# A change to a kernel

A Trainium2 kernel in Tile for eight cores. Each change is traced through the code before it is run; then its result is given, and at the end why.

## The inputs

From the reference program:

~~~python
D_MODEL = 1024
BATCH = 1
SEQ = 1024
DEPTH = 1
CHUNK = 64
Q_BLOCK = 128
HEAD_DIM = 64
A_HEADS = 4
A_VDIM = 2 * HEAD_DIM
B_HEADS = 8
B_LEFT_CHUNKS = 8
B_BAND = (B_LEFT_CHUNKS + 1) * CHUNK
B_REL_CLIP = 128
C_HEADS = 8
T5_BUCKETS = 32
T5_MAX_DIST = 2048
N_BRANCH = 3
A_QK_W = A_HEADS * 2 * HEAD_DIM
A_V_W = A_HEADS * A_VDIM
B_W = B_HEADS * HEAD_DIM
C_W = C_HEADS * HEAD_DIM
IN_WIDTH = 2 * A_QK_W + A_V_W + 3 * B_W + 3 * C_W + C_HEADS + N_BRANCH * D_MODEL
D_FF = -(-8 * D_MODEL // (3 * 256)) * 256
RMS_EPS = 1e-6
NEG_INF = -1e30
kernel_name = "hybrid_gated_diff_band_forget_block"
_drawn_inputs = setup_float32
def setup_float32(seed: int = 0) -> dict:
    key = jax.random.key(0)
    ks = jax.random.split(key, 20)
    f32 = jnp.float32
    nrm = lambda k, shape, s: jax.random.normal(k, shape, f32) * s
    return {
        "x": nrm(ks[0], (BATCH, SEQ, D_MODEL), 1.0),
        "norm_mix_g": 1.0 + nrm(ks[1], (DEPTH, D_MODEL), 0.05),
        "w_in": nrm(ks[2], (DEPTH, D_MODEL, IN_WIDTH), D_MODEL ** -0.5),
        "b_forget": jax.random.uniform(ks[3], (DEPTH, C_HEADS), f32, 2.0, 6.0),
        "diff_lambda": nrm(ks[4], (DEPTH, 4, HEAD_DIM), 0.1),
        "diff_subln_g": 1.0 + nrm(ks[5], (DEPTH, A_VDIM), 0.05),
        "t5_table": nrm(ks[6], (T5_BUCKETS, A_HEADS), 0.5),
        "b_rel_table": nrm(ks[7], (DEPTH, B_REL_CLIP + CHUNK, B_HEADS), 0.5),
        "w_br_a": nrm(ks[8], (DEPTH, A_V_W, D_MODEL), A_V_W ** -0.5),
        "w_br_b": nrm(ks[9], (DEPTH, B_W, D_MODEL), B_W ** -0.5),
        "w_br_c": nrm(ks[10], (DEPTH, C_W, D_MODEL), C_W ** -0.5),
        "w_out": nrm(ks[11], (DEPTH, D_MODEL, D_MODEL), D_MODEL ** -0.5),
        "norm_ffn_g": 1.0 + nrm(ks[12], (DEPTH, D_MODEL), 0.05),
        "w_gate_up": nrm(ks[13], (DEPTH, D_MODEL, 2 * D_FF), D_MODEL ** -0.5),
        "w_down": nrm(ks[14], (DEPTH, D_FF, D_MODEL), D_FF ** -0.5),
        "final_norm_g": 1.0 + nrm(ks[15], (D_MODEL,), 0.05),
    }
def setup_float32(seed=0):
    import zlib
    import numpy as np
    out = dict(_drawn_inputs(seed))
    spreads = {}
    factors = {'diff_lambda': 50.801}
    for name, (base, spread) in spreads.items():
        noise = np.random.default_rng([zlib.crc32(name.encode()), seed]).standard_normal(out[name].shape)
        drawn = base * np.exp(spread * noise) if base else spread * noise
        out[name] = __import__('jax').numpy.asarray(drawn.astype(out[name].dtype))
    for name, factor in factors.items():
        out[name] = (out[name] * factor).astype(out[name].dtype)
    return out
def setup_inputs():
    return {k: jnp.asarray(v).astype(jnp.bfloat16) for k, v in setup_float32(0).items()}
~~~

## The kernel

This version passes the check below.

~~~python
import numpy as np
import ml_dtypes
import concourse.bass as bass
import concourse.tile as tile
from concourse import mybir
from concourse.kernels.custom_comms.operand import get_peer_info
from concourse.libnrt import PhysicalAddress, logical_to_physical_core_id
F32 = mybir.dt.float32
BF = mybir.dt.bfloat16
ACT = mybir.ActivationFunctionType
OP = mybir.AluOpType
P = 128
S = 1024
D = 1024
DC = 8
NT = 8
DFF = 2816
BIG = 1e30
EPS = 1e-6
ALL8 = ("core_a", "core_b", "hbm")
GROUPS = [list(range(8))]
RING = 13
def input_shard_spec():
    return {
        "x": (None, ALL8, None),
        "t5_table": (None, ("core_a", "core_b")),
        "b_rel_table": (None, None, ALL8),
    }
def root_peers(arm):
    rank = arm.logical % 8
    base = arm.logical - rank
    pas = [
        PhysicalAddress.from_phys(
            logical_to_physical_core_id(base + r, arm.node_id_4, trn_type="TRN2"), node_id=arm.node_id_4
        )
        for r in range(8)
    ]
    return rank, [None] + [get_peer_info(pas[r], pas[0]) for r in range(1, 8)]
def t5_onehot():
    nb = 16
    max_exact = 8
    rel = np.arange(1152) - 1023
    n = np.abs(rel)
    nf = np.maximum(n, 1).astype(np.float32)
    large = max_exact + (
        np.log(nf / np.float32(max_exact)) / np.float32(np.log(2048 / max_exact)) * np.float32(nb - max_exact)
    ).astype(np.int32)
    large = np.minimum(large, nb - 1)
    bucket = np.where(rel > 0, nb, 0) + np.where(n < max_exact, n, large)
    oh = np.zeros((32, 1152), np.float32)
    oh[bucket, np.arange(1152)] = 1.0
    return oh.astype(ml_dtypes.bfloat16)
def kernel(tc, ins, outs):
    nc = tc.nc
    out = outs[0]
    pe, dve, act, pool, sp_ = nc.tensor, nc.vector, nc.scalar, nc.gpsimd, nc.sync
    w_in = ins["w_in"][:, :, :].rearrange("o (k p) c -> p (o k) c", p=P)
    pid_sp = nc.sync.partition_id()
    ident_np = np.eye(P, dtype=np.float32)
    cb = np.zeros((P, 3 * P), np.float32)
    cb[:, 0:P] = ident_np
    cb[:, P:2 * P] = ident_np[::-1]
    cb[:, 2 * P:][np.arange(P)[:, None] < np.arange(P)[None, :]] = BIG
    tri_np = np.triu(np.ones((P, P), np.float32)).view(ml_dtypes.bfloat16)
    cb_d = nc.inline_tensor(np.concatenate([cb.astype(ml_dtypes.bfloat16), tri_np], axis=1), name="cb_c")
    oh_d = nc.inline_tensor(t5_onehot(), name="t5oh_c")
    vrow_d = nc.dram_tensor("vrow", [1, 2048], BF)
    from contextlib import ExitStack
    with ExitStack() as es:
        const = es.enter_context(tc.sbuf_pool(name="const", bufs=1))
        ring = es.enter_context(tc.sbuf_pool(name="ring", bufs=RING))
        ps = es.enter_context(tc.psum_pool(name="ps", bufs=1))
        work = es.enter_context(tc.sbuf_pool(name="work", bufs=2))
        fes = es.enter_context(ExitStack())
        front = fes.enter_context(tc.sbuf_pool(name="front", bufs=1))
        ees = es.enter_context(ExitStack())
        early = ees.enter_context(tc.sbuf_pool(name="early", bufs=1, side="right"))
        def psS(name):
            return ps.tile([P, 1024], F32, name=name, tag="S", bufs=2)
        def psT(name):
            return ps.tile([P, 1024], BF, name=name, tag="T", bufs=2)
        def psG(name):
            return ps.tile([P, 512], F32, name=name, tag="G", bufs=1)
        def psO(name):
            return ps.tile([P, 512], F32, name=name, tag="O", bufs=1)
        cbt = const.tile([P, 5 * P], BF, name="cbt")
        tri = cbt[:, 3 * P:5 * P].bitcast(F32)
        ident, flipi, cmask = cbt[:, 0:P], cbt[:, P:2 * P], cbt[:, 2 * P:3 * P]
        xo = const.tile([P, D], BF, name="xo")
        graw = const.tile([8, P], BF, name="graw")
        grawf = const.tile([8, P], BF, name="grawf")
        wf8 = const.tile([P, DC, 8], BF, name="wf8")
        oh = work.tile([P, 1024], F32, name="oh", tag="sb", bufs=2)[:].bitcast(BF)[0:32, 0:1152]
        t5c = const.tile([32, 1], BF, name="t5c")
        brow = const.tile([1, 192], BF, name="brow")
        gfin = const.tile([P, D], BF, name="gfin")
        bfg = const.tile([P, 8], BF, name="bfg")
        nhalf = const.tile([P, 8], F32, name="nhalf")
        pool.memset(nhalf[:], -0.5)
        mone = const.tile([P, 1], F32, name="mone")
        pool.memset(mone[:], -1.0)
        onesf = const.tile([P, P], F32, name="onesf")
        pool.memset(onesf[:], 1.0)
        qA = front.tile([P, S], BF, name="qA")
        kA = front.tile([P, S], BF, name="kA")
        qB = front.tile([P, S], BF, name="qB")
        qC = front.tile([P, S], BF, name="qC")
        dve.memset(qA[64:128, :], 0.0)
        dve.memset(kA[64:128, :], 0.0)
        dve.memset(qB[64:128, :], 0.0)
        dve.memset(qC[0:64, :], 0.0)
        hTt = early.tile([P, 4, 8, 2, P], BF, name="hT")
        lfr = const.tile([P, 8, 1], F32, name="lfr")
        rA = const.tile([P, 8, 128], BF, name="rA")
        rB = const.tile([P, 8, 64], BF, name="rB")
        rC = const.tile([P, 8, 64], BF, name="rC")
        ces = es.enter_context(ExitStack())
        cc = ces.enter_context(tc.collective(replica_groups=GROUPS, shared_outs=[hTt[:], lfr[:], rA[:], rB[:], rC[:]], sems=8))
        def exchange(k, dst, src, **kw):
            inc = cc.remote_dma_broadcast_einops(dst, src, remote_sem=cc.sems[k], **kw)
            cc.wait_inc(cc.sems[k], inc, acquire=[dst])
        def a2a(k, dst, src):
            exchange(k, dst[:], src[:], rearrange="R P S F -> S P R F")
        warm = const.tile([P, 8], F32, name="warm")
        act.activation(warm[:], onesf[:, 0:8], ACT.Ln)
        nc.sync.dma_start(out=xo[:], in_=ins["x"][:, :, :].rearrange("o t d -> (o t) d"))
        act.dma_start(out=graw[:], in_=ins["norm_mix_g"][:, :].rearrange("o (k p) -> (o k) p", p=P))
        act.dma_start(out=cbt[:], in_=cb_d[:, :])
        act.dma_start(out=bfg[:], in_=ins["b_forget"][:, :].partition_broadcast(P).rearrange("p o h -> p (o h)"))
        act.dma_start(out=wf8[:], in_=w_in[:, :, 4608:4616], allow_slow_non_contiguous=True)
        pool.dma_start(out=t5c[:], in_=ins["t5_table"][:, :])
        pool.dma_start(out=oh, in_=oh_d[:, :])
        pool.dma_start(out=brow[:], in_=ins["b_rel_table"][:, :, :].rearrange("o n h -> o (n h)"))
        wtiles = {}
        wdmas = []
        def sync_after(a, b):
            tc.add_manual_dep(a.ins, b.ins.name,
                              mybir.DependencyInfo(mybir.DependencyClass.Sync, mybir.DependencyReason.DATA),
                              reason="order of transfers")
        def wload(key, shape, src, lag=2):
            t = ring.tile([P, 4096], BF, name=f"w_{key}", tag="w")
            v = t[:, 0:shape[0] * shape[1]].rearrange("p (a b) -> p a b", a=shape[0])
            ins_ = nc.sync.dma_start(out=v, in_=src)
            if not wdmas:
                sync_after(ins_, cc.last_trigger)
            if len(wdmas) >= lag:
                sync_after(ins_, wdmas[-lag])
            wdmas.append(ins_)
            wtiles[key] = v
        wq = early.tile([P, DC, 128], BF, name="wq")
        wk = early.tile([P, DC, 128], BF, name="wk")
        wa = early.tile([P, DC, 128], BF, name="wa")
        wv = early.tile([P, DC, 256], BF, name="wv")
        p64 = pid_sp * 64
        vsrc = (pid_sp // 2) * 128
        def slices(*items):
            return [nc.sync.dma_start(out=dst, in_=w_in[:, :, bass.ds(col, n)], allow_slow_non_contiguous=True)
                    for dst, col, n in items]
        slices((wa[:, :, 0:64], p64, 64), (wa[:, :, 64:128], 512 + p64, 64),
               (wq[:, :, 0:64], 1536 + p64, 64), (wq[:, :, 64:128], 3072 + p64, 64),
               (wk[:, :, 0:64], 2048 + p64, 64), (wk[:, :, 64:128], 3584 + p64, 64))
        vdmas = slices((wv[:, :, 0:128], 1024 + vsrc, 128), (wv[:, :, 128:192], 2560 + p64, 64),
                       (wv[:, :, 192:256], 4096 + p64, 64))
        after_ho = [vdmas[0]]
        dl = const.tile([P, 256], BF, name="dl")
        sg = const.tile([P, 128], BF, name="sg")
        def load_rest():
            for b in range(3):
                if b == 1:
                    nc.sync.dma_start(out=grawf[:], in_=ins["norm_ffn_g"][:, :].rearrange("o (k p) -> (o k) p", p=P))
                    nc.sync.dma_start(out=dl[:], in_=ins["diff_lambda"][:, :, :].rearrange("o a b -> o (a b)").partition_broadcast(P).rearrange("p o h -> p (o h)"))
                    nc.sync.dma_start(out=gfin[:], in_=ins["final_norm_g"][:].unsqueeze(0).partition_broadcast(P).rearrange("p o h -> p (o h)"))
                    nc.sync.dma_start(out=sg[:], in_=ins["diff_subln_g"][:, :].partition_broadcast(P).rearrange("p o h -> p (o h)"))
                for h in range(2):
                    c0 = 4616 + b * 1024 + h * 512
                    wload(f"g{b}{h}", (8, 512), w_in[:, :, c0:c0 + 512])
            for n in ("a", "c", "b"):
                wload(f"br{n}", (4, 1024), ins["w_br_" + n][:, :, :].rearrange("o (k p) c -> p (o k) c", p=P))
            wo_d = ins["w_out"][:, :, :].rearrange("o (k p) c -> p (o k) c", p=P)
            for h in range(2):
                wload(f"out{h}", (8, 512), wo_d[:, :, h * 512:(h + 1) * 512])
            gu_d = ins["w_gate_up"][:, :, :].rearrange("o (k p) c -> p (o k) c", p=P)
            for j in range(6):
                n = 512 if j < 5 else 256
                wload(f"gt{j}", (8, n), gu_d[:, :, j * 512:j * 512 + n])
                wload(f"up{j}", (8, n), gu_d[:, :, DFF + j * 512:DFF + j * 512 + n])
            wd_d = ins["w_down"][:, :, :].rearrange("o (k p) c -> p (o k) c", p=P)
            for j in range(6):
                n = 4 if j < 5 else 2
                wload(f"dn{j}", (n, 1024), wd_d[:, j * 4:j * 4 + n, :])
        s2x = work.tile([P, 2], F32, name="s2x", tag="s2")
        rx = work.tile([P, 1], F32, name="rx", tag="r2")
        junk = work.tile([P, D], BF, name="jkx", tag="pb", bufs=3)
        act.activation(junk[:, 0:512], xo[:, 0:512], ACT.Square, accum_out=s2x[:, 0:1])
        dve.tensor_tensor_reduce(junk[:, 512:], xo[:, 512:], xo[:, 512:], 1.0, 0.0, OP.mult, OP.add, s2x[:, 1:2])
        dve.tensor_scalar(s2x[:, 0:1], s2x[:, 0:1], s2x[:, 1:2], D * EPS, OP.add, OP.add)
        pool.tensor_tensor(rx[:], s2x[:, 0:1], nhalf[:, 0:1], OP.pow)
        gcol = const.tile([P, 16], F32, name="gcol")
        gbf = psO("gps")[:].bitcast(BF)
        pe.transpose(gbf[:, 0:8], graw[:, :], ident[0:8, 0:8])
        hx = work.tile([P, D], BF, name="hx", tag="pt", bufs=3)
        dve.tensor_scalar(hx[:, 0:512], xo[:, 0:512], rx[:], 32.0, OP.mult, OP.mult)
        hsc = dve.tensor_scalar(hx[:, 512:], xo[:, 512:], rx[:], 32.0, OP.mult, OP.mult)
        with tc.issue_after(hsc.ins):
            dve.tensor_copy(gcol[:, 0:8], gbf[:, 0:8])
        ho = const.tile([P, DC, P], BF, name="ho")
        tp = psT("tpx")
        tq = psT("tqx")
        for k in range(8):
            tmm = pe.transpose((tp if k < 4 else tq)[:, (k % 4) * P:(k % 4 + 1) * P], hx[:, k * P:(k + 1) * P], ident)
        for k0 in (0, 2):
            dve.tensor_tensor(ho[:, k0:k0 + 2, :], tp[:, k0 * P:(k0 + 2) * P].rearrange("p (a b) -> p a b", a=2),
                              gcol[:, k0:k0 + 2].unsqueeze(2).to_broadcast([P, 2, P]), OP.mult)
        for k in range(4, 8):
            evh = act.activation(ho[:, k, :], tq[:, (k - 4) * P:(k - 3) * P], ACT.Identity, scale=gcol[:, k:k + 1])
        sync_after(after_ho[0], evh)
        for q in range(4):
            exchange(q, hTt[:, q].rearrange("p r k t -> p r (k t)"),
                     ho[:, 2 * q:2 * q + 2, :].rearrange("p k t -> p (k t)"), repeat="R p f -> S p R f")
        fps = psO("fps")
        for k in range(DC):
            pe.matmul(fps[:, 0:8], ho[:, k, :], wf8[:, k, :], start=(k == 0), stop=(k == DC - 1))
        bff = const.tile([P, 8], F32, name="bff")
        fcol = const.tile([P, 8], F32, name="fcol")
        fab = const.tile([P, 8], F32, name="fab")
        lfs = const.tile([P, 8, 1], F32, name="lfs")
        lfsf = lfs[:].rearrange("p a b -> p (a b)")
        with tc.issue_after(evh.ins):
            with tc.issue_after(hsc.ins):
                dve.tensor_copy(bff[:], bfg[:])
                dve.tensor_tensor(fcol[:], fps[:, 0:8], bff[:], OP.add)
                dve.scalar_tensor_tensor(fab[:], fcol[:], -1.0, fcol[:], OP.mult, OP.max)
                act.activation(fab[:], fab[:], ACT.Exp, scale=-1.0)
                act.activation(fab[:], fab[:], ACT.Ln, bias=1.0)
                act.activation(warm[:], warm[:], ACT.Exp)
                dve.scalar_tensor_tensor(lfsf, fcol[:], 0.0, fab[:], OP.min, OP.subtract)
        a2a(4, lfr, lfs)
        lfv = lfr[:].rearrange("p a b -> p (a b)")
        def hTk(k, r0, rn):
            return hTt[:, k // 2, r0:r0 + rn, k % 2, :]
        flip = [0]
        def evac(dst, src, scale=None):
            flip[0] ^= 1
            if flip[0]:
                if scale is None:
                    act.copy(dst, src)
                else:
                    act.activation(dst, src, ACT.Identity, scale=scale)
            else:
                if scale is None:
                    dve.tensor_copy(dst, src)
                else:
                    dve.tensor_scalar(dst, src, scale, None, OP.mult)
        va = work.tile([P, 1024], BF, name="va", tag="pb", bufs=3)
        vb = work.tile([P, 1024], BF, name="vb", tag="pb", bufs=3)
        vps = psS("vps")
        vps2 = psG("vps2")
        with tc.issue_after(tmm.ins):
            for n0 in (0, 512):
                pe.matmul(vps[0:1, n0:n0 + 512], t5c[:], oh[:, n0:n0 + 512], start=True, stop=True)
        with tc.issue_after(tmm.ins):
            pe.matmul(vps2[0:1, 0:128], t5c[:], oh[:, 1024:1152], start=True, stop=True)
        with tc.issue_after(evh.ins):
            act.activation(va[0:1, :], vps[0:1, :], ACT.Copy, scale=-1.0)
        with tc.issue_after(evh.ins):
            act.activation(vb[0:1, 0:128], vps2[0:1, 0:128], ACT.Copy, scale=-1.0)
        vbb = vb[0:1, 128:896]
        with tc.issue_after(hsc.ins):
            dve.tensor_scalar(vbb[:, 0:511], brow[0:1, 0:1].to_broadcast([1, 511]), -1.0, None, OP.mult)
            dve.tensor_scalar(vbb[:, 511:703], brow[0:1, :], -1.0, None, OP.mult)
            dve.tensor_scalar(vbb[:, 703:768], brow[0:1, 191:192].to_broadcast([1, 65]), -1.0, None, OP.mult)
        nc.sync.dma_start(out=vrow_d[:, 0:1024], in_=va[0:1, :])
        nc.sync.dma_start(out=vrow_d[:, 1024:1920], in_=vb[0:1, 0:896])
        TA = const.tile([P, 1024], BF, name="TA")
        TB = const.tile([P, 640], BF, name="TB")
        vflat = vrow_d[:, :]
        H1 = work.tile([P, 1024], BF, name="H1", tag="pt", bufs=3)
        H2 = work.tile([P, 1024], BF, name="H2", tag="pt", bufs=3)
        nc.sync.dma_start(out=H1[:], in_=bass.AP(vflat.tensor, 0, [[1, P], [1, 1024]]))
        nc.sync.dma_start(out=H2[:, 0:640], in_=bass.AP(vflat.tensor, 1152, [[1, P], [1, 640]]))
        load_rest()
        kBC = front.tile([P, S], BF, name="kBC")
        vv = front.tile([P, NT, 256], BF, name="vv")
        gT = const.tile([P, 3, 8, P], BF, name="gT")
        def gate(b, h):
            pg = psG("pg")
            wt = wtiles[f"g{b}{h}"]
            for c in range(4):
                for k in range(DC):
                    pe.matmul(pg[:, c * P:(c + 1) * P], wt[:, k, c * P:(c + 1) * P], ho[:, k, :],
                              start=(k == 0), stop=(k == DC - 1))
            act.activation(gT[:, b, h * 4:(h + 1) * 4, :], pg[:].rearrange("p (a b) -> p a b", a=4), ACT.Tanh, scale=0.5)
        def sevac(dst, src, scale, eng):
            if eng == 0:
                act.activation(dst, src, ACT.Copy, scale=scale)
            else:
                dve.tensor_scalar(dst, src, scale, None, OP.mult)
        wps = psG("wps")
        for _ in range(5):
            pe.matmul(wps[:], ho[:, 0, :], ho[:, 0:4, :], start=True, stop=True)
        pa = psS("pa")
        pq = psS("pq")
        pk = [psG("pk0"), psO("pk1")]
        HS = [slice(0, 512), slice(512, 1024)]
        for q in range(4):
            for wt_, dst in ((wa, lambda hh: pa[:, HS[hh]]), (wq, lambda hh: pq[:, HS[hh]]), (wk, lambda hh: pk[hh][:])):
                for hh in range(2):
                    for k in range(2 * q, 2 * q + 2):
                        qmm = pe.matmul(dst(hh), wt_[:, k, :], hTk(k, 4 * hh, 4), start=(k == 0), stop=(k == DC - 1))
        dve.tensor_copy(kA[0:64, :], pa[64:128, :])
        act.activation(qA[0:64, :], pa[0:64, :], ACT.Copy, scale=-0.125)
        act.activation(qB[0:64, :], pq[0:64, :], ACT.Copy, scale=-0.125)
        dve.tensor_scalar(qC[64:128, :], pq[64:128, :], -0.125, None, OP.mult)
        act.copy(kBC[:, 0:512], pk[0][:])
        dve.tensor_copy(kBC[:, 512:1024], pk[1][:])
        with tc.issue_after(qmm.ins):
            for n0, eng in ((0, dve.tensor_copy), (512, act.copy)):
                hps = psT("hps")[:].bitcast(F32)
                pe.matmul(hps, flipi, H1[:, n0:n0 + 512], start=True, stop=True)
                eng(TA[:, n0:n0 + 512], hps)
            hpb = psG("hpb")
            pe.matmul(hpb[:], flipi, H2[:, 0:512], start=True, stop=True)
            act.copy(TB[:, 0:512], hpb[:])
            hpc = psO("hpc")
            pe.matmul(hpc[:, 0:128], flipi, H2[:, 512:640], start=True, stop=True)
            dve.tensor_copy(TB[:, 512:640], hpc[:, 0:128])
        dve.memset(TA[0:64, 960:1024], BIG)
        dve.memset(TB[0:64, 576:640], BIG)
        dve.memset(TB[64:128, 0:64], BIG)
        lex = const.tile([P, 8], F32, name="lex")
        dve.tensor_tensor_scan(lex[:], onesf[:, 0:8], lfv, 0.0, OP.mult, OP.add)
        dve.tensor_tensor(lex[:], lex[:], lfv, OP.subtract)
        cbc = front.tile([P, S], F32, name="cbc")
        def make_cbc(hf):
            cps = psG("cps")
            for i in range(4):
                ii = hf * 4 + i
                lr = work.tile([P, P], F32, name="lr", tag="lr")
                dve.tensor_scalar(lr[:], tri, lfv[:, ii:ii + 1], lex[:, ii:ii + 1], OP.mult, OP.add)
                pe.matmul(cps[:, i * P:(i + 1) * P], onesf[:], lr[:], start=True, stop=True)
            act.copy(cbc[:, hf * 512:(hf + 1) * 512], cps[:])
        def pvt(i):
            return psT("pv")[:].bitcast(F32) if i % 4 < 2 else (psG("pv") if i % 4 == 2 else psO("pv"))
        def vproj(i):
            pv = pvt(i)
            for k in range(DC):
                pe.matmul(pv[:, 0:256], hTk(k, i, 1).rearrange("p a b -> p (a b)"), wv[:, k, :], start=(k == 0), stop=(k == DC - 1))
            evac(vv[:, i, :], pv[:, 0:256])
        sA = const.tile([P, NT, 128], BF, name="sA")
        sB = const.tile([P, NT, 64], BF, name="sB")
        sC = const.tile([P, NT, 64], BF, name="sC")
        jobs = [0]
        def attend(br, i):
            lo = max(0, i - 4) if br == "b" else 0
            nb = i + 1 - lo
            w = nb * P
            k0 = lo * P
            q, kk = {"a": (qA, kA), "b": (qB, kBC), "c": (qC, kBC)}[br]
            sp = psS("sp")
            for c in range(0, w, 512):
                n = min(512, w - c)
                last = c + n == w
                pe.matmul(sp[:, c:c + n], q[:, i * P:(i + 1) * P], kk[:, k0 + c:k0 + c + n],
                          start=True, stop=not (last and br == "c"))
                if last and br == "c":
                    pe.matmul(sp[:, w - P:w], ident, cmask, start=False, stop=True)
            if br == "a":
                t = TA[:, 1024 - w:1024]
            elif br == "b":
                t = TB[:, 640 - w:640]
            else:
                t = cbc[:, 0:w]
            sb = work.tile([P, 1024], F32, name="sb", tag="sb", bufs=2)
            mn = work.tile([P, 1], F32, name="mn", tag="mn", bufs=4)
            dve.tensor_tensor_reduce(sb[:, 0:w], t, sp[:, 0:w], 1.0, 3.0e38, OP.add, OP.min, mn[:])
            pb = work.tile([P, 1024], BF, name="pb", tag="pb", bufs=3)
            ls = work.tile([P, 1], F32, name="ls", tag="ls", bufs=4)
            act.activation(pb[:, 0:w], sb[:, 0:w], ACT.Exp, bias=mn[:], scale=-1.0, accum_out=ls[:])
            rl = work.tile([P, 1], F32, name="rl", tag="rl", bufs=4)
            pool.tensor_tensor(rl[:], ls[:], mone[:], OP.pow)
            tp = psT("ptp")
            for j in range(nb):
                pe.transpose(tp[:, j * P:(j + 1) * P], pb[:, j * P:(j + 1) * P], ident)
            pt = work.tile([P, 1024], BF, name="pt", tag="pt", bufs=3)
            dve.tensor_copy(pt[:, 0:w], tp[:, 0:w])
            v0, vn = {"a": (0, 128), "b": (128, 64), "c": (192, 64)}[br]
            po = psO("po")
            for j in range(nb):
                pe.matmul(po[:, 0:vn], pt[:, j * P:(j + 1) * P], vv[:, lo + j, v0:v0 + vn],
                          start=(j == 0), stop=(j == nb - 1))
            dst = {"a": sA, "b": sB, "c": sC}[br]
            act.activation(dst[:, i, :], po[:, 0:vn], ACT.Identity, scale=rl[:])
        for i in range(8):
            vproj(i)
        for i in range(8):
            attend("a", i)
            if i in (3, 4):
                make_cbc(i - 3)
        ees.close()
        late = es.enter_context(tc.sbuf_pool(name="late", bufs=1, side="right", reuse_waits="tile"))
        a2a(5, rA, sA)
        for i in range(8):
            attend("c", i)
        a2a(6, rC, sC)
        lt = late.tile([P, 128], F32, name="lt")
        ld = late.tile([P, 2], F32, name="ld")
        lam = late.tile([P, 1], F32, name="lam")
        dlv = dl[:].rearrange("p (a b) -> p a b", a=4)
        dve.tensor_tensor(lt[:].rearrange("p (a b) -> p a b", a=2), dlv[:, 0::2, :], dlv[:, 1::2, :], OP.mult)
        dve.reduce_sum(ld[:], lt[:].rearrange("p (a b) -> p a b", a=2), axis=mybir.AxisListType.X)
        act.activation(ld[:], ld[:], ACT.Exp)
        dve.tensor_tensor(lam[:], ld[:, 1:2], ld[:, 0:1], OP.subtract)
        dve.tensor_scalar(lam[:], lam[:], -0.2, None, OP.add)
        sgs = late.tile([P, 128], F32, name="sgs")
        dve.tensor_scalar(sgs[:], sg[:], 0.8 * 128 ** 0.5, None, OP.mult)
        oa = late.tile([P, 4, 128], F32, name="oa")
        dve.scalar_tensor_tensor(oa[:], rA[:, 1::2, :], lam[:], rA[:, 0::2, :], OP.mult, OP.add)
        oss = late.tile([P, 4], F32, name="oss")
        orr = late.tile([P, 4], F32, name="orr")
        oj = late.tile([P, 4, 128], BF, name="oj")
        for h in range(4):
            dve.tensor_tensor_reduce(oj[:, h, :], oa[:, h, :], oa[:, h, :], 1.0, 0.0, OP.mult, OP.add, oss[:, h:h + 1])
        dve.tensor_scalar(oss[:], oss[:], 128 * EPS, None, OP.add)
        pool.tensor_tensor(orr[:], oss[:], nhalf[:, 0:4], OP.pow)
        oan = late.tile([P, 4, 128], BF, name="oan")
        for h in range(4):
            dve.scalar_tensor_tensor(oan[:, h, :], oa[:, h, :], orr[:, h:h + 1], sgs[:], OP.mult, OP.mult)
        for i in range(7, -1, -1):
            attend("b", i)
        a2a(7, rB, sB)
        for b, h in ((0, 0), (0, 1), (1, 0), (1, 1), (2, 0), (2, 1)):
            gate(b, h)
        ces.close()
        srcs = {"a": oan[:].rearrange("p a b -> p (a b)"), "b": rB[:].rearrange("p a b -> p (a b)"),
                "c": rC[:].rearrange("p a b -> p (a b)")}
        mT = late.tile([P, 8, P], BF, name="mT")
        acc = late.tile([P, 2, 512], F32, name="acc")
        for step, (bi, n) in enumerate(((0, "a"), (2, "c"), (1, "b"))):
            tp = psS("otp")[:].bitcast(BF)
            for j in range(4):
                pe.transpose(tp[:, j * P:(j + 1) * P], srcs[n][:, j * P:(j + 1) * P], ident)
            o = late.tile([P, 4, P], BF, name=f"oT{n}")
            act.copy(o[:].rearrange("p a b -> p (a b)"), tp[:, 0:512])
            wt = wtiles[f"br{n}"]
            for h in range(2):
                pb_ = psT("pbr")[:].bitcast(F32) if step == 1 else (psO("pbr") if h else psG("pbr"))[:]
                for c in range(4):
                    cc_ = h * 4 + c
                    for k in range(4):
                        pe.matmul(pb_[:, c * P:(c + 1) * P], wt[:, k, cc_ * P:(cc_ + 1) * P], o[:, k, :],
                                  start=(k == 0), stop=(k == 3))
                gsl = gT[:, bi, h * 4:(h + 1) * 4, :].rearrange("p a b -> p (a b)")
                if step == 0:
                    dve.scalar_tensor_tensor(acc[:, h, :], gsl, 1.0, pb_, OP.add, OP.mult)
                else:
                    t = work.tile([P, 512], F32, name="mt", tag="th", bufs=2)[:]
                    dve.scalar_tensor_tensor(t, gsl, 1.0, pb_, OP.add, OP.mult)
                    dst = acc[:, h, :] if step == 1 else mT[:, h * 4:(h + 1) * 4, :].rearrange("p a b -> p (a b)")
                    dve.tensor_tensor(dst, acc[:, h, :], t, OP.add)
        fes.close()
        last = es.enter_context(tc.sbuf_pool(name="last", bufs=1, reuse_waits="tile"))
        x1 = late.tile([P, D], F32, name="x1")
        x1b = work.tile([P, D], BF, name="x1b", tag="pb", bufs=3)
        x1j = work.tile([P, D], BF, name="x1j", tag="pb", bufs=3)
        s2 = late.tile([P, 2], F32, name="s2")
        r2 = late.tile([P, 1], F32, name="r2")
        h2T = late.tile([P, DC, P], BF, name="h2T")
        gbf = psO("gps2")[:].bitcast(BF)
        pe.transpose(gbf[:, 0:8], grawf[:, :], ident[0:8, 0:8])
        dve.tensor_copy(gcol[:, 8:16], gbf[:, 0:8])
        pout = [psT("pout0")[:].bitcast(F32), psT("pout1")[:].bitcast(F32)]
        for kk_ in range(2):
            for h in range(2):
                for k in range(4 * kk_, 4 * kk_ + 4):
                    pe.matmul(pout[h], mT[:, k, :], wtiles[f"out{h}"][:, k, :], start=(k == 0), stop=(k == DC - 1))
        for h in range(2):
            sl = slice(h * 512, (h + 1) * 512)
            dve.scalar_tensor_tensor(x1b[:, sl], pout[h], 0.5, xo[:, sl], OP.mult, OP.add)
            tp = (psG("tpf") if h == 0 else psO("tqf"))[:].bitcast(BF)
            for k in range(4):
                pe.transpose(tp[:, k * P:(k + 1) * P], x1b[:, h * 512 + k * P:h * 512 + (k + 1) * P], ident)
            if h == 0:
                dve.tensor_tensor(h2T[:, 0:4, :], tp[:, 0:512].rearrange("p (a b) -> p a b", a=4),
                                  gcol[:, 8:12].unsqueeze(2).to_broadcast([P, 4, P]), OP.mult)
            else:
                dve.tensor_tensor(h2T[:, 4:8, :], tp[:, 0:512].rearrange("p (a b) -> p a b", a=4),
                                  gcol[:, 12:16].unsqueeze(2).to_broadcast([P, 4, P]), OP.mult)
        for h in range(2):
            sl = slice(h * 512, (h + 1) * 512)
            dve.scalar_tensor_tensor(x1[:, sl], pout[h], 0.5, xo[:, sl], OP.mult, OP.add)
            act.activation(x1j[:, sl], x1[:, sl], ACT.Square, accum_out=s2[:, h:h + 1])
        dve.tensor_scalar(s2[:, 0:1], s2[:, 0:1], s2[:, 1:2], D * EPS, OP.add, OP.add)
        pool.tensor_tensor(r2[:], s2[:, 0:1], nhalf[:, 0:1], OP.pow)
        rdg = work.tile([P, P], F32, name="rdg", tag="lr")
        dve.tensor_scalar(rdg[:], ident, r2[:], 32.0, OP.mult, OP.mult)
        rps = psO("rps")
        rb = late.tile([P, P], F32, name="rb")
        rbb = rb[:].unsqueeze(1)
        aT = late.tile([P, 22, P], BF, name="aT")
        for j in range(6):
            nch = 4 if j < 5 else 2
            w = nch * P
            pp = psS("fgu")
            pg, pu = pp[:, 0:512], pp[:, 512:1024]
            for ks in ((0, 8),):
                for dst, nm in ((pg, "gt"), (pu, "up")):
                    wt = wtiles[f"{nm}{j}"]
                    for c in range(nch):
                        for k in range(*ks):
                            pe.matmul(dst[:, c * P:(c + 1) * P], wt[:, k, c * P:(c + 1) * P], h2T[:, k, :],
                                      start=(k == 0), stop=(k == DC - 1))
            if j == 0:
                pe.matmul(rps[:, 0:P], onesf[:], rdg[:], start=True, stop=True)
                act.copy(rb[:], rps[:, 0:P])
            gu = work.tile([P, 1024], F32, name="gu", tag="sb", bufs=2)
            th = work.tile([P, 512], F32, name="th", tag="th", bufs=2)
            g3 = gu[:, 0:w].rearrange("p (a b) -> p a b", b=P)
            u3 = gu[:, 512:512 + w].rearrange("p (a b) -> p a b", b=P)
            rbx = rbb.to_broadcast([P, nch, P])
            dve.tensor_tensor(g3, pg[:, 0:w].rearrange("p (a b) -> p a b", b=P), rbx, OP.mult)
            act.activation(th[:, 0:w], gu[:, 0:w], ACT.Tanh, scale=0.5)
            dve.tensor_tensor(u3, pu[:, 0:w].rearrange("p (a b) -> p a b", b=P), rbx, OP.mult)
            dve.scalar_tensor_tensor(th[:, 0:w], th[:, 0:w], 1.0, gu[:, 0:w], OP.add, OP.mult)
            dve.tensor_tensor(aT[:, j * 4:j * 4 + nch, :].rearrange("p a b -> p (a b)"), th[:, 0:w], gu[:, 512:512 + w], OP.mult)
        x2 = work.tile([P, D], F32, name="x2", tag="sb", bufs=2)
        x2g = work.tile([P, 256], F32, name="x2g", tag="lr2", bufs=1)
        s3 = late.tile([P, 3], F32, name="s3")
        r3 = late.tile([P, 1], F32, name="r3")
        junk = work.tile([P, D], BF, name="junk", tag="pb", bufs=3)
        y01 = work.tile([P, D], BF, name="y01", tag="pt", bufs=3)
        z = work.tile([P, 256], BF, name="z", tag="z", bufs=1)
        r32 = late.tile([P, 1], F32, name="r32")
        ra = late.tile([P, 8], F32, name="ra")
        ya = last.tile([P, 8, 768], BF, name="ya")
        za = last.tile([P, 8, 256], BF, name="za")
        pool.memset(ya[:], 0.0)
        pool.memset(za[:], 0.0)
        pool.memset(ra[:], 0.0)
        od = out[:, :, :].rearrange("o (r p) d -> p (o r) d", p=P)
        chunks = ((0, 512), (512, 768), (768, 1024))
        pds = (psG("pd0"), psO("pd1"), psT("pd2")[:].bitcast(F32))
        with tc.collective(replica_groups=GROUPS, shared_outs=[ya[:], za[:], ra[:]], sems=2) as fc:
            for ci, (c0, c1) in enumerate(chunks):
                pd = pds[ci]
                for k in range(22):
                    pe.matmul(pd[:, 0:c1 - c0], aT[:, k, :], wtiles[f"dn{k // 4}"][:, k % 4, c0:c1], start=(k == 0), stop=(k == 21))
                dve.scalar_tensor_tensor(x2[:, c0:c1], pd[:, 0:c1 - c0], 0.5, x1[:, c0:c1], OP.mult, OP.add)
                act.activation(junk[:, c0:c1], x2[:, c0:c1], ACT.Square, accum_out=s3[:, ci:ci + 1])
                if ci < 2:
                    dve.tensor_tensor(y01[:, c0:c1], x2[:, c0:c1], gfin[:, c0:c1], OP.mult)
                if ci == 1:
                    dve.tensor_scalar(s3[:, 0:1], s3[:, 0:1], s3[:, 1:2], D * EPS, OP.add, OP.add)
                    for arm in tc.SwitchCoreId([mybir.EngineType.Pool], n=256):
                        rank, peers = root_peers(arm)
                        if rank:
                            p_ = peers[rank]
                            for a0, a1 in chunks[:2]:
                                fc.remote_dma(ya[:, rank, a0:a1], y01[:, a0:a1], remote_sem=fc.sems[0], pid=p_.peer_pid,
                                              routing_id=p_.peer_routing_id, dma_engine_mask=p_.peer_dma_mask)
                        else:
                            fc.wait_entry_barrier(synchronizes=[ya[:]])
                            fc.wait_inc(fc.sems[0], 2 * sum(p.peer_dma_mask.bit_count() for p in peers[1:]), acquire=[ya[:]])
            dve.tensor_tensor(s3[:, 0:1], s3[:, 0:1], s3[:, 2:3], OP.add)
            pool.tensor_tensor(r3[:], s3[:, 0:1], nhalf[:, 0:1], OP.pow)
            dve.tensor_tensor(x2g[:], x2[:, 768:1024], gfin[:, 768:1024], OP.mult)
            dve.tensor_scalar(r32[:], r3[:], 32.0, None, OP.mult)
            dve.tensor_scalar(z[:], x2g[:], r3[:], 32.0, OP.mult, OP.mult)
            for arm in tc.SwitchCoreId([mybir.EngineType.Pool], n=256):
                rank, peers = root_peers(arm)
                if rank:
                    p_ = peers[rank]
                    for dst_, src_ in ((ra[:, rank:rank + 1], r32[:]), (za[:, rank, :], z[:])):
                        fc.remote_dma(dst_, src_, remote_sem=fc.sems[1], pid=p_.peer_pid,
                                      routing_id=p_.peer_routing_id, dma_engine_mask=p_.peer_dma_mask)
                else:
                    fc.wait_entry_barrier(synchronizes=[za[:], ra[:]])
                    fc.wait_inc(fc.sems[1], 2 * sum(p.peer_dma_mask.bit_count() for p in peers[1:]), acquire=[za[:], ra[:]])
        act.dma_start(out=od[:, 0, 768:1024], in_=z[:])
        dve.tensor_scalar(y01[:, 0:768], y01[:, 0:768], r32[:], None, OP.mult)
        act.dma_start(out=od[:, 0, 0:768], in_=y01[:, 0:768])
        nc.sync.dma_start(out=od[:, 1:8, 768:1024], in_=za[:, 1:8, :])
        for r in range(1, 8):
            rr_ = ra[:, r:r + 1]
            if r in (3, 7):
                act.activation(ya[:, r, :], ya[:, r, :], ACT.Identity, scale=rr_)
            else:
                dve.tensor_scalar(ya[:, r, :], ya[:, r, :], rr_, None, OP.mult)
        nc.sync.dma_start(out=od[:, 1:4, 0:768], in_=ya[:, 1:4, :])
        act.dma_start(out=od[:, 4:8, 0:768], in_=ya[:, 4:8, :])
~~~

## The check

Each version is built for the chip and then run in the instruction-level simulator with its race detector on. The run must end, and the outputs must be finite and agree with the reference within bounds. A version can fail by a data race, a semaphore race, a deadlock, NaN or inf, wrong values, a read of memory that it has not written, or a refusal by the build. The simulator fills memory that was never written with NaN and refuses most reads of bytes that still belong to an earlier tile. Tile gives a tile its slot at its first write; tiles of one tag take their slots in the order in which the code first writes them, while other ready work may be reordered; a deadlock over slots is found when the kernel is built.

## Change 1, to the kernel above

~~~diff
--- before.py
+++ after.py
@@ -19,7 +19,7 @@
 EPS = 1e-6
 ALL8 = ("core_a", "core_b", "hbm")
 GROUPS = [list(range(8))]
-RING = 13
+RING = 11
 def input_shard_spec():
     return {
         "x": (None, ALL8, None),
@@ -109,13 +109,16 @@
         dve.memset(kA[64:128, :], 0.0)
         dve.memset(qB[64:128, :], 0.0)
         dve.memset(qC[0:64, :], 0.0)
-        hTt = early.tile([P, 4, 8, 2, P], BF, name="hT")
+        hTt = const.tile([P, 4, 8, 2, P], BF, name="hT")
+        gT = [const.tile([P, 8, P], BF, name=f"gT{b}") for b in range(3)]
+        gS = [const.tile([P, 8, P], BF, name=f"gS{b}") for b in range(3)]
+        wg = [const.tile([P, DC, P], BF, name=f"wg{b}") for b in range(3)]
         lfr = const.tile([P, 8, 1], F32, name="lfr")
         rA = const.tile([P, 8, 128], BF, name="rA")
         rB = const.tile([P, 8, 64], BF, name="rB")
         rC = const.tile([P, 8, 64], BF, name="rC")
         ces = es.enter_context(ExitStack())
-        cc = ces.enter_context(tc.collective(replica_groups=GROUPS, shared_outs=[hTt[:], lfr[:], rA[:], rB[:], rC[:]], sems=8))
+        cc = ces.enter_context(tc.collective(replica_groups=GROUPS, shared_outs=[hTt[:], lfr[:], rA[:], rB[:], rC[:]] + [t[:] for t in gT], sems=11))
         def exchange(k, dst, src, **kw):
             inc = cc.remote_dma_broadcast_einops(dst, src, remote_sem=cc.sems[k], **kw)
             cc.wait_inc(cc.sems[k], inc, acquire=[dst])
@@ -165,15 +168,12 @@
         dl = const.tile([P, 256], BF, name="dl")
         sg = const.tile([P, 128], BF, name="sg")
         def load_rest():
-            for b in range(3):
-                if b == 1:
+            if True:
+                if True:
                     nc.sync.dma_start(out=grawf[:], in_=ins["norm_ffn_g"][:, :].rearrange("o (k p) -> (o k) p", p=P))
                     nc.sync.dma_start(out=dl[:], in_=ins["diff_lambda"][:, :, :].rearrange("o a b -> o (a b)").partition_broadcast(P).rearrange("p o h -> p (o h)"))
                     nc.sync.dma_start(out=gfin[:], in_=ins["final_norm_g"][:].unsqueeze(0).partition_broadcast(P).rearrange("p o h -> p (o h)"))
                     nc.sync.dma_start(out=sg[:], in_=ins["diff_subln_g"][:, :].partition_broadcast(P).rearrange("p o h -> p (o h)"))
-                for h in range(2):
-                    c0 = 4616 + b * 1024 + h * 512
-                    wload(f"g{b}{h}", (8, 512), w_in[:, :, c0:c0 + 512])
             for n in ("a", "c", "b"):
                 wload(f"br{n}", (4, 1024), ins["w_br_" + n][:, :, :].rearrange("o (k p) c -> p (o k) c", p=P))
             wo_d = ins["w_out"][:, :, :].rearrange("o (k p) c -> p (o k) c", p=P)
@@ -276,29 +276,28 @@
         vflat = vrow_d[:, :]
         H1 = work.tile([P, 1024], BF, name="H1", tag="pt", bufs=3)
         H2 = work.tile([P, 1024], BF, name="H2", tag="pt", bufs=3)
+        slices(*[(wg[b][:], 4616 + b * 1024 + pid_sp * 128, 128) for b in range(3)])
         nc.sync.dma_start(out=H1[:], in_=bass.AP(vflat.tensor, 0, [[1, P], [1, 1024]]))
         nc.sync.dma_start(out=H2[:, 0:640], in_=bass.AP(vflat.tensor, 1152, [[1, P], [1, 640]]))
         load_rest()
         kBC = front.tile([P, S], BF, name="kBC")
         vv = front.tile([P, NT, 256], BF, name="vv")
-        gT = const.tile([P, 3, 8, P], BF, name="gT")
-        def gate(b, h):
-            pg = psG("pg")
-            wt = wtiles[f"g{b}{h}"]
-            for c in range(4):
-                for k in range(DC):
-                    pe.matmul(pg[:, c * P:(c + 1) * P], wt[:, k, c * P:(c + 1) * P], ho[:, k, :],
-                              start=(k == 0), stop=(k == DC - 1))
-            act.activation(gT[:, b, h * 4:(h + 1) * 4, :], pg[:].rearrange("p (a b) -> p a b", a=4), ACT.Tanh, scale=0.5)
+        def gate(b):
+            for hf in range(2):
+                pg = psG("pg")
+                for c in range(2):
+                    for k in range(DC):
+                        pe.matmul(pg[:, c * 256:(c + 1) * 256], wg[b][:, k, :], hTk(k, hf * 4 + c * 2, 2),
+                                  start=(k == 0), stop=(k == DC - 1))
+                act.activation(gS[b][:, hf * 4:hf * 4 + 4, :].rearrange("p a b -> p (a b)"), pg[:], ACT.Tanh, scale=0.5)
         def sevac(dst, src, scale, eng):
             if eng == 0:
                 act.activation(dst, src, ACT.Copy, scale=scale)
             else:
                 dve.tensor_scalar(dst, src, scale, None, OP.mult)
-        wps = psG("wps")
+        pa = psS("pa")
         for _ in range(5):
-            pe.matmul(wps[:], ho[:, 0, :], ho[:, 0:4, :], start=True, stop=True)
-        pa = psS("pa")
+            pe.matmul(pa[:, 0:512], ho[:, 0, :], ho[:, 0:4, :], start=True, stop=True)
         pq = psS("pq")
         pk = [psG("pk0"), psO("pk1")]
         HS = [slice(0, 512), slice(512, 1024)]
@@ -340,7 +339,7 @@
                 pe.matmul(cps[:, i * P:(i + 1) * P], onesf[:], lr[:], start=True, stop=True)
             act.copy(cbc[:, hf * 512:(hf + 1) * 512], cps[:])
         def pvt(i):
-            return psT("pv")[:].bitcast(F32) if i % 4 < 2 else (psG("pv") if i % 4 == 2 else psO("pv"))
+            return psT("pv")[:].bitcast(F32) if i < 2 else (psO("pv") if i == 3 else psG("pv"))
         def vproj(i):
             pv = pvt(i)
             for k in range(DC):
@@ -350,7 +349,7 @@
         sB = const.tile([P, NT, 64], BF, name="sB")
         sC = const.tile([P, NT, 64], BF, name="sC")
         jobs = [0]
-        def attend(br, i):
+        def scores(br, i):
             lo = max(0, i - 4) if br == "b" else 0
             nb = i + 1 - lo
             w = nb * P
@@ -364,6 +363,13 @@
                           start=True, stop=not (last and br == "c"))
                 if last and br == "c":
                     pe.matmul(sp[:, w - P:w], ident, cmask, start=False, stop=True)
+            return sp
+        def attend(br, i, sp=None):
+            lo = max(0, i - 4) if br == "b" else 0
+            nb = i + 1 - lo
+            w = nb * P
+            if sp is None:
+                sp = scores(br, i)
             if br == "a":
                 t = TA[:, 1024 - w:1024]
             elif br == "b":
@@ -390,12 +396,15 @@
                           start=(j == 0), stop=(j == nb - 1))
             dst = {"a": sA, "b": sB, "c": sC}[br]
             act.activation(dst[:, i, :], po[:, 0:vn], ACT.Identity, scale=rl[:])
-        for i in range(8):
+        sps = [scores("a", 0), scores("a", 1)]
+        for i in range(4):
             vproj(i)
         for i in range(8):
-            attend("a", i)
-            if i in (3, 4):
-                make_cbc(i - 3)
+            attend("a", i, sps[i] if i < 2 else None)
+            if i < 4:
+                vproj(i + 4)
+            if i in (4, 5):
+                make_cbc(i - 4)
         ees.close()
         late = es.enter_context(tc.sbuf_pool(name="late", bufs=1, side="right", reuse_waits="tile"))
         a2a(5, rA, sA)
@@ -428,8 +437,9 @@
         for i in range(7, -1, -1):
             attend("b", i)
         a2a(7, rB, sB)
-        for b, h in ((0, 0), (0, 1), (1, 0), (1, 1), (2, 0), (2, 1)):
-            gate(b, h)
+        for q, b in enumerate((0, 2, 1)):
+            gate(b)
+            a2a(8 + q, gT[b], gS[b])
         ces.close()
         srcs = {"a": oan[:].rearrange("p a b -> p (a b)"), "b": rB[:].rearrange("p a b -> p (a b)"),
                 "c": rC[:].rearrange("p a b -> p (a b)")}
@@ -449,7 +459,7 @@
                     for k in range(4):
                         pe.matmul(pb_[:, c * P:(c + 1) * P], wt[:, k, cc_ * P:(cc_ + 1) * P], o[:, k, :],
                                   start=(k == 0), stop=(k == 3))
-                gsl = gT[:, bi, h * 4:(h + 1) * 4, :].rearrange("p a b -> p (a b)")
+                gsl = gT[bi][:, h * 4:(h + 1) * 4, :].rearrange("p a b -> p (a b)")
                 if step == 0:
                     dve.scalar_tensor_tensor(acc[:, h, :], gsl, 1.0, pb_, OP.add, OP.mult)
                 else:
@@ -497,18 +507,24 @@
         rb = late.tile([P, P], F32, name="rb")
         rbb = rb[:].unsqueeze(1)
         aT = late.tile([P, 22, P], BF, name="aT")
+        fgu = [psS("fgu0"), psS("fgu1")]
+        def gu_mm(j, pp, o, c, k0, k1):
+            wt = wtiles[f"{('gt', 'up')[o]}{j}"]
+            for k in range(k0, k1):
+                pe.matmul(pp[:, o * 512 + c * P:o * 512 + (c + 1) * P], wt[:, k, c * P:(c + 1) * P], h2T[:, k, :],
+                          start=(k == 0), stop=(k == DC - 1))
+        for k0 in (0, 4):
+            for j in range(2):
+                for o in range(2):
+                    gu_mm(j, fgu[j], o, 0, k0, k0 + 4)
         for j in range(6):
             nch = 4 if j < 5 else 2
             w = nch * P
-            pp = psS("fgu")
+            pp = fgu[j] if j < 2 else psS("fgu")
             pg, pu = pp[:, 0:512], pp[:, 512:1024]
-            for ks in ((0, 8),):
-                for dst, nm in ((pg, "gt"), (pu, "up")):
-                    wt = wtiles[f"{nm}{j}"]
-                    for c in range(nch):
-                        for k in range(*ks):
-                            pe.matmul(dst[:, c * P:(c + 1) * P], wt[:, k, c * P:(c + 1) * P], h2T[:, k, :],
-                                      start=(k == 0), stop=(k == DC - 1))
+            for o in range(2):
+                for c in range(1 if j < 2 else 0, nch):
+                    gu_mm(j, pp, o, c, 0, 8)
             if j == 0:
                 pe.matmul(rps[:, 0:P], onesf[:], rdg[:], start=True, stop=True)
                 act.copy(rb[:], rps[:, 0:P])
~~~

### Trace

1. Hunks in order.
   - `RING` goes 13 to 11: tag "w" in pool `ring`, 8192 B per slot.
   - `hTt` moves from `early` to `const`. New `const` tiles are three each of `gT`, `gS` and `wg`; `sems` goes 8 to 11 and the `gT` tiles join `shared_outs`.
   - `load_rest` loses the six `g{b}{h}` loads.
   - `slices` loads `wg` at column `4616 + b * 1024 + pid_sp * 128`. `gate(b)` now reads `wg` and `hTk`, writes `gS`, and uses tag G.
   - The warm-up matmuls write `pa` (tag S) instead of `wps`.
   - `pvt` picks T, G, O differently. `scores` is split from `attend`; two score tiles are written early and `vproj` is interleaved.
   - Each gate is followed by `a2a(8 + q, gT[b], gS[b])`; `gsl` reads `gT[bi]`.
   - `fgu` splits the first column of j = 0, 1 into two k halves.

2. Gate data. Does `gT[b]` hold what `gsl` expects? Core r loads feature columns r·128 to r·128+127 of branch b. `gate` contracts them with `hTk(k, hf*4 + c*2, 2)`: hf=0, c=0 gives token blocks 0–1; hf=1, c=1 gives blocks 6–7. So `gS[b][p, s, t]` is feature r·128+p for token t of block s. `rearrange="R P S F -> S P R F"` sends slot s to core s in slot r. The receiver has feature block r in slot r, and `gT[bi][:, h * 4:(h + 1) * 4, :]` reads those blocks. Indices agree. The three passes use (0,8), (2,9), (1,10), below `sems=11`, one semaphore per exchange, each with `acquire=[dst]`.

3. Gate PSUM. Each `pg` is one bank: c=0 covers columns 0–255 and finishes k=7 before c=1 starts columns 256–511. The second start clears only bits, and no first-half matmul follows. The 256-column moving view has free dims 2×128. Tanh reads the whole bank.

4. Removed users. Does any line still read `wtiles["g00"]`? The only reader was the old `gate`, replaced. `load_rest` still issues `grawf`, `dl`, `gfin`, `sg`. The 23 remaining loads start with three `br`, two `out`, and gt0, up0, gt1, up1, gt2, up2 in the 11 slots. Load 12 (gt3) needs the slot of `bra`, whose readers do not need gt3. The SP queue holds only later loads and final stores behind it, while `wg`, H1 and H2 precede it. No cycle.

5. PSUM slots in attention. Tag S: `pa`, `pq`, then scores for a0 and a1, which take the two slots once `pa` and `pq` are evacuated. `attend("a", 0, sps[0])` releases the first through its reduction before `scores("a", 2)` asks for it. Projections 0 and 1 use T, 2 uses G, 3 uses O, 4–7 use G. Trip i=0 needs only `vv[:, 0]`; trip 3 uses blocks 0–3; trip 7 finds block 7 written after trip 3. `make_cbc` runs after trips 4 and 5, before branch c. `wv` is last read in trip 3, before `ees.close()`. Nothing circular here.

6. Warm-up in `pa[:, 0:512]`: five start/stop matmuls, then the real q=0, k=0 matmul starts again in that bank. TensorE matmuls complete in program order, so the real sum replaces it.

7. Split FFN groups. For j=0, o=0, c=0, k 0–3 are issued, then the other three (j, o) pairs, then k 4–7. `fgu0` and `fgu1` have two banks each, so each open group has its own bank. Columns c=1..3 start only after c=0 stops. The Trainium skill's PSUM page says a second first-matmul in a bank clears bits of an open group; none is open.

8. Space. Growth in `const` is 16384 (`hTt`) + 6144 (`gS`) + 6144 (`wg`), with `gT` still 6144; the ring returns 16384. The permanent pools thus gain 12288 B. Is there room? Bytes per partition, small tiles rounded to 32:
   - `const` without the four groups: cbt 1280, xo 2048, graw+grawf 512, wf8 128, t5c 32, brow 384, gfin 2048, bfg+nhalf+mone 96, onesf 512, lfr 32, rA/rB/rC 4096, warm 32, dl+sg 768, gcol 64, ho 2048, four forget tiles 128, TA+TB 3328, lex 32, sA/sB/sC 4096: 21664. With 34816 for `hTt`, `gT`, `gS`, `wg`: 56480.
   - `ring`: 11 × 8192 = 90112.
   - `work`: sb 8192, pb 6144, pt 6144, th 4096, lr 1024, lr2 1024, z 512, s2/r2 128, mn/ls/rl 384: 27648.
   - Base: 174240.
   - `front`: four q/k 8192, kBC 2048, vv 4096, cbc 4096: 18432.
   - `early` now: 3 × 2048 + 4096 = 10240. Base + front + early = 202912.

9. That first peak fits under 208 KiB = 212992, the usable figure on the Trainium skill's SBUF page. The later peak needs `late`: lt 512, ld+lam 64, sgs 512, oa 2048, oss+orr 64, oj+oan 2048, mT 2048, acc 4096, three oT 3072 (14464 so far), then x1 4096, s2+r2 64, h2T 2048, rb 512, aT 5632, s3/r3/r32/ra 128: 26944. All tags are distinct with `bufs=1`, so none share.

10. Does closing `front` rescue it? `last` replaces it with ya 12288 + za 4096 = 16384. Base + last + late = 174240 + 16384 + 26944 = 217568, over by 4576. Should `late` be placed whole beside `front`, the sum is 174240 + 18432 + 26944 = 219616, over by 6624. Rounding accounts for only a few hundred bytes, so unpadded sizes do not close the gap.

11. Cross-check on the old version: base 27808 + 106496 + 27648 = 161952. With front and early (26624): 207008; with front and late: 207328; with last and late: 205280. All are below 212992, consistent with it building. Moving `hTt` out of a region that `late` reused made its 16384 B permanent, and two ring slots only offset that move; `gS` and `wg` add 12288 with some 5.7 KB formerly free.

12. Weighing: data flow, semaphores, PSUM groups and slot order close. The space excess is independent of schedule and is met at the build, before anything runs. The forecast is a refusal for lack of SBUF; the remaining doubt is the exact usable limit of the builder.

Verdict before the run: the build refuses it (chance of passing: 20 in 100).

### Result

The version was refused by the build.

~~~text
ValueError: Not enough space for pool "late" with 26.3125 kb per partition, max_allocated=0 in MemoryType.SB. There was 19.6875 kb per partition left
Pool allocated at kernel.py:456
~~~

## Trying a fix

Steps 8 to 10 found this fault: "late" needs 26.3125 kb (26944 B) beside `front`, with 19.6875 kb (20160 B) left, so 6784 B must be freed; step 10 counted 6624. One ring slot, 8192 B, supplies it and leaves every gate tile in place.

~~~diff
--- before.py
+++ after.py
@@ -20,5 +20,5 @@
 ALL8 = ("core_a", "core_b", "hbm")
 GROUPS = [list(range(8))]
-RING = 11
+RING = 10
 def input_shard_spec():
     return {
~~~

With ten slots 28352 B remain for `late`, 1408 more than it needs, and `last` (16384 B) fits where `front` (18432 B) was. The first ten loads end with gt2, so the split over gt0, up0, gt1 and up1 has its weights. up2 waits for bra, and dn4 and dn5 for gt3 and up3, all read earlier: no cycle is seen. A fault in the gate exchanges that the refusal hid remains the main risk. Chance of passing: 80 in 100.

The patched version passed the check.

The patched version passed, so the build now places `late` and `last`, and the gate exchanges that the refusal hid ran without a fault in the simulator; nothing was run on a chip. The patch cures the shortage. It gives up one more weight tile held ahead, so each load from the twelfth on waits for a slot used one load later than before, and up2, the eleventh, now waits for the slot of bra. Moving `gS` alone out of the live pools would free only 6144 B, too little.

## Why change 1 failed

The rule comes from the message: pools live together must fit one partition, and a pool counts with its whole size beside the pools open when it is opened, here with `front` still open because `fes.close()` comes later. The sizes come from the code. Before the change `late` followed an `early` that still held `hTt`, whose 16384 B came free at `ees.close()`: 161952 + 18432 + 26944 = 207328, which fits.

On a chip. The build refuses this version, so no program exists and nothing reaches a chip.

The trace in hindsight. The forecast of a refusal was right, and steps 8 to 11 decided it.

Step 10 is false in its two excesses, "over by 4576" and "over by 6624". By the message the second is 6784, which puts the limit for the pools counted at 212832, 160 B under the 212992 taken in step 9 from the Trainium skill's SBUF page; the printed code does not explain the 160. Against 212832 the first excess would be 4736. For the same reason the "some 5.7 KB formerly free" of step 11 was 5504 B.

The lead case of step 10, `last` beside `late`, is not the one reported: `late` is refused earlier, with `front` still open, the case step 10 put second. The doubt in step 12 about the usable limit is settled by the message.

The closures in steps 2 to 7 do not bear on this failure, and the patched version, which passed, keeps the lines they trace apart from `RING`. The trace named no second fault, and the run showed none.

To carry over. When a tile moves from a pool that is closed into one that stays open, add up every pool live at the moment the next pool opens, together with the whole size of that next pool, and set the ring slots given back against all the permanent bytes gained.
